# A change to a kernel

A Trainium2 kernel in raw Bass. Each change is traced through the code before it is run; then its result is given, and at the end why.

## The inputs

From the reference program:

~~~python
D_MODEL = 1024
BATCH = 1
SEQ = 512
DEPTH = 1
RWKV_HEAD_DIM = 64
RWKV_HEADS = D_MODEL // (2 * RWKV_HEAD_DIM)
RWKV_WIDTH = RWKV_HEADS * RWKV_HEAD_DIM
DECAY_LORA = 64
ICLR_LORA = 64
GATE_LORA = 128
GN_EPS = 64e-5
N_DIR = 2
DA_HEAD_DIM = 64
DA_HEADS = D_MODEL // (4 * DA_HEAD_DIM)
DA_V_DIM = 2 * DA_HEAD_DIM
DA_QK_WIDTH = DA_HEADS * 2 * DA_HEAD_DIM
DA_V_WIDTH = DA_HEADS * DA_V_DIM
SUBLN_EPS = 1e-5
Q_BLOCK = 128
ROPE_THETA = 500000.0
ROPE_DIM = DA_HEAD_DIM // 4
D_FF = 4 * D_MODEL
PLE_DIM = 256
N_BRANCH = 2
RMS_EPS = 1e-6
RWKV_COLS = 3 * RWKV_WIDTH + N_DIR * DECAY_LORA + N_DIR * ICLR_LORA + GATE_LORA
DA_COLS = 2 * DA_QK_WIDTH + DA_V_WIDTH
GATE_COLS = N_BRANCH * D_MODEL
IN_COLS = RWKV_COLS + DA_COLS + GATE_COLS
CTX_LEN = 256
GRID_W = 64
RET_HEADS = 4
RET_DK = 128
RET_DV = 128
RET_CHUNK = 128
RET_W = RET_HEADS * RET_DV
RET_SCALE = RET_DK ** -0.5
ATT_HEADS = 8
ATT_KV_HEADS = 2
ATT_GROUP = ATT_HEADS // ATT_KV_HEADS
ATT_HD = 64
EPS = 1e-6
def setup_inputs(seed=0):
    out = dict(first_inputs(seed))
    for name, value in second_inputs(seed + 1).items():
        if name != "x":
            out[name + "_2"] = value
    return out
def setup_inputs(seed=0):
    import zlib
    import numpy as np
    out = dict(_drawn_inputs(seed))
    spreads = {}
    factors = {'rwkv_w2': 8.0,
     'rwkv_a2': 7.043,
     'rwkv_k_k': 4.258,
     'rwkv_k_a': 3.56,
     'rwkv_ln_w': 4.355,
     'rwkv_ln_b': 8.0,
     'da_lk1': 5.232,
     'da_lq2': 5.833,
     'da_lk2': 8.0,
     'da_subln_w': 2.758,
     'norm_ple': 8.0,
     'c_ctx_2': 3.975,
     'norm1_g_2': 8.0,
     'norm2_g_2': 22.745,
     'ret_gn_g_2': 8.0,
     'q_norm_g_2': 8.0,
     'k_norm_g_2': 8.0,
     'final_norm_g_2': 7.596}
    for name, (base, spread) in spreads.items():
        noise = np.random.default_rng([zlib.crc32(name.encode()), seed]).standard_normal(out[name].shape)
        drawn = base * np.exp(spread * noise) if base else spread * noise
        out[name] = jnp.asarray(drawn.astype(out[name].dtype))
    for name, factor in factors.items():
        out[name] = (out[name] * factor).astype(out[name].dtype)
    return out
~~~

## The kernel

This version passes the check below. Parts that the changes do not touch are left out, as marked.

~~~python
from contextlib import ExitStack
import numpy as np
import concourse.bass as bass
from concourse import mybir
F32 = mybir.dt.float32
F32R = mybir.dt.float32r
ALU = mybir.AluOpType
ACT = mybir.ActivationFunctionType
AX_X = mybir.AxisListType.X
P = 128
D = 1024
T = 512
# ... lines 13 to 15 left out
RW = 512
RT = RW // P
CH = 64
NCH = T // CH
R_TILES = 15
# ... lines 21 to 31 left out
KEYS = TC + T
# ... lines 33 to 68 left out
    before = [lambda row, col: row < col, lambda row, col: row > col]
# ... lines 70 to 125 left out
MOD_PARTS = 6
# ... lines 127 to 132 left out
class Program:
    def __init__(self, nc, ctx, dram):
        self.nc, self.ctx, self.dram = nc, ctx, dram
        self.pair = [ctx.enter_context(nc.psum_tensor(f"pair{i}", [P, 1024], F32)) for i in range(4)]
        self.bank = [self.pair[i // 2][:, 512 * (i % 2):512 * (i % 2) + 512] for i in range(8)]
# ... lines 138 to 153 left out
    def sem(self, name):
        return self.ctx.enter_context(self.nc.semaphore(name))
# ... lines 156 to 161 left out
    def room(self, start, end):
        at = [self.room_start + 1024 * start]
# ... lines 164 to 222 left out
def gemm_block(pr, hi, lo, stages, first_ahead=(), pe_after=nothing, act_after=nothing, dve_after=nothing, sp_after=nothing,
# ... lines 224 to 226 left out
    pr.plan([stage.jobs[n] for stage, n in order])
    first, first_tile, tiles, end = pr.first_job, pr.first_tile, pr.taken - pr.first_tile, pr.taken
    behind()
    batches, at = [], 0
# ... lines 231 to 333 left out
        self.pr, self.Q, self.out_hi, self.out_lo = pr, Q, out_hi, out_lo
# ... lines 335 to 369 left out
        pr, nc, s, Q = self.pr, self.pr.nc, self.s, self.Q
# ... lines 371 to 421 left out
        pr, nc, s = self.pr, self.pr.nc, self.s
# ... lines 423 to 465 left out
        pr, nc, s, Q, small = self.pr, self.pr.nc, self.s, self.Q, self.small
# ... lines 467 to 493 left out
        pr, nc, s = self.pr, self.pr.nc, self.s
# ... lines 495 to 502 left out
            nc.vector.tensor_scalar(prob[:, 0, :], prob[:, 0, :], w[:, 4:5], None, ALU.mult).then_inc(s["scaled"], 1)
# ... lines 504 to 520 left out
        self.pr, self.jobs, self.Q, self.beside, self.norm, self.x_in, self.consts_in, self.rstd = (
            pr, jobs, Q, beside, norm, x_in, consts_in, rstd)
# ... lines 523 to 574 left out
class Shift(Stage):
    def __init__(self, pr, jobs, U, pad, beside, spill, rstd, gates, activations):
        self.pr, self.jobs, self.U, self.pad, self.beside, self.spill, self.rstd = pr, jobs, U, pad, beside, spill, rstd
        self.gates, self.activations = gates, activations
        self.scaled, self.own, self.added, self.zeroed = (pr.opening("shift_" + k) for k in ("scaled", "own", "added", "zeroed"))
# ... lines 580 to 583 left out
    def act(self, act, n, bank, done):
        pr, nc = self.pr, self.pr.nc
# ... lines 586 to 593 left out
        nc.scalar.mul(self.U(t), self.pad[:, n % 2, 1:T + 1], pr.c["own_weight"][:, t:t + 1]).then_inc(self.own, 1)
    def add(self, dve, n):
        pr, nc, pad, t = self.pr, self.pr.nc, self.pad, RWKV_ORDER[n]
        U = self.U(t)
        dve.wait_ge(self.own, n + 1)
        nc.vector.scalar_tensor_tensor(U, pad[:, n % 2, 0:T], pr.param("mu_prev")(t), U, ALU.mult, ALU.add).then_inc(self.added, 1)
        dve.wait_ge(self.added, 2 * n + 1)
        nc.vector.scalar_tensor_tensor(U, pad[:, n % 2, 2:T + 2], pr.param("mu_next")(t), U, ALU.mult, ALU.add).then_inc(self.added, 1)
# ... lines 602 to 622 left out
    def __init__(self, pr, x, x_hi=None, x_lo=None, gain=None):
        self.pr, self.x, self.gain, self.x_hi, self.x_lo = pr, x, gain, x_hi, x_lo
        self.use, self.split = pr.sum_uses, pr.sum_splits
# ... lines 626 to 634 left out
        pr, nc, u = self.pr, self.pr.nc, self.use
# ... lines 636 to 647 left out
        pr = self.pr
# ... lines 649 to 654 left out
        pr, nc, u = self.pr, self.pr.nc, self.use
# ... lines 656 to 667 left out
        pr, nc, u = self.pr, self.pr.nc, self.use
# ... lines 669 to 673 left out
        pr, nc, u = self.pr, self.pr.nc, self.use
# ... lines 675 to 677 left out
        pr, nc, u = self.pr, self.pr.nc, self.use
        act.wait_ge(pr.sum_done, u + 1)
        nc.scalar.activation(rstd, pr.bank[7], ACT.Ln, scale=1.0 / D, bias=pr.eps(0)).then_inc(pr.sum_log, 1)
    def finish_exp(self, act, rstd):
        pr, nc, u = self.pr, self.pr.nc, self.use
# ... lines 683 to 694 left out
        self.pr, self.x, self.rstd, self.out_gain, self.first = pr, x, rstd, out_gain, first
# ... lines 696 to 698 left out
        self.squared, self.added, self.summed, self.log, self.made = (
            lambda n: (pr.sum_squared, KT * u + n), lambda n: (pr.sum_added, (KT - 2) * u + n), lambda n: (pr.sum_done, u + n),
            lambda n: (pr.sum_log, u + n), lambda n: (pr.sum_rstd, u + n))
        self.scaled = pr.sem(f"{name}_scaled")
# ... lines 703 to 709 left out
        pr, nc = self.pr, self.pr.nc
# ... lines 711 to 723 left out
        pr, nc, cols = self.pr, self.pr.nc, self.cols(half)
# ... lines 725 to 729 left out
        pr, nc = self.pr, self.pr.nc
# ... lines 731 to 739 left out
        pr, nc, cols = self.pr, self.pr.nc, self.cols(half)
# ... lines 741 to 753 left out
class GainedSum(NormSum):
# ... lines 755 to 760 left out
    def act(self, act, k):
        pr, nc, u = self.pr, self.pr.nc, self.use
        if k == 0:
            for i in range(2):
                nc.scalar.copy(self.x_hi[:, :, 0, TC + i], self.shift).then_inc(self.shift_hi, 1)
# ... lines 766 to 772 left out
        pr, nc = self.pr, self.pr.nc
# ... lines 774 to 780 left out
        nc.vector.scalar_tensor_tensor(lo, x, self.gain(k), hi.bitcast(F32), ALU.mult, ALU.subtract).then_inc(pr.sum_lo, 1)
def split_parts(x_hi, x_lo, n):
    return [(x_hi[:, k, :], x_lo[:, k, :]) for k in range(n)]
# ... lines 784 to 790 stand in the diff
        self.pr, self.first, self.parts, self.rstd, self.w_hi, self.staged, self.spill = pr, first, parts, rstd, w_hi, staged, spill
        self.hi_made, self.lo_made, self.out, self.stored = (pr.sem("gate_" + k) for k in ("hi", "lo", "out", "stored"))
        self.back = [pr.sem(f"gate_back{i}") for i in range(2)]
        self.tiles, self.point_of, taken = [], {}, 0
        for point, n in enumerate(self.STEPS):
# ... lines 796 to 802 left out
    def low_point(self, j):
        at, pair = self.point_of[j] + 3, self.point_of[j] + 3 - self.start_of_pairs
# ... lines 805 to 816 left out
        pr, nc = self.pr, self.pr.nc
        for at in self.tiles[point]:
# ... lines 819 to 831 left out
    def high(self, act, j):
        pr = self.pr
# ... lines 834 to 836 left out
        pr.nc.scalar.copy(self.w_hi[:, j % 2, :], self.weight(j)).then_inc(self.hi_made, 1)
# ... lines 838 to 841 left out
        pr = self.pr
# ... lines 843 to 846 left out
        pr = self.pr
# ... lines 848 to 865 left out
def rwkv_block(pr, U, w_lora, room, spare, gates, back, room_free, earlier):
    nc, c = pr.nc, pr.c
    with ExitStack() as ctx:
# ... lines 869 to 876 left out
        dirs = []
        for d in range(2):
# ... lines 879 to 882 left out
            fixed = dict(
# ... lines 884 to 886 left out
                Phi=R[:, :, 0:64], Z=E, BhN=td("bhn", [P, TB, P]), KhN=td("khn", [P, TB, P]))
            ends = td("ends", [P, 2, NCH]) if d else None
            dirs.append([dict(fixed, pin=pin[:, j], ends=ends[:, j] if d else None, Rt=rkb[:, j, 0, :], Kt=rkb[:, j, 1, :], Bh=rkb[:, j, 2, :], RK=rkb[:, j, 0:2, :],
                              Kh=kh[:, j, :], Rb=kh[:, j, :], N=rkb[:, j, 1:3, :].rearrange("p a (q t) -> p (a q) t", t=P))
                         for j in range(2)])
# ... lines 892 to 903 stand in the diff
        def inc(a, d):
            return a["pin"][:, :, 1 - d:1 - d + CH]
        def chunks(x):
            return x.rearrange("p (n t) -> p n t", n=NCH)
        def decay_ends(a, d, cols):
            return a["ends"][:, cols].unsqueeze(2) if d else a["pin"][:, cols, CH:CH + 1]
# ... lines 910 to 913 left out
        def by_token(which, d):
            return which[:, d, :].unsqueeze(1).unsqueeze(1).to_broadcast([P, 2, TB, 64])
        def by_head(x):
            return x.rearrange("p (h b) t -> p h b t", h=2)
        ORDER = [list(range(NCH)), list(range(NCH))[::-1]]
        ZOUTS = 2 * (NCH - 2)
        FIXED = (8, 8, 0, 4, 4, 4, 4)
        heads = [(hh, b) for hh in range(2) for b in range(TB)]
        in_turn = [(b, hh) for b in range(TB) for hh in range(2)]
        rows64 = lambda h: slice(64 * h, 64 * h + 64)
        wide = lambda x: x.unsqueeze(1).to_broadcast([P, 8, 64])
        with nc.Block() as block:
            @block.sync
            def _(sp):
# ... lines 928 to 930 left out
                sp.wait_ge(s["exps"], 4 * RT)
                sp.wait_ge(s["bk"], 2 * RT)
                sp.wait_ge(s["scaled"], 8 * RT)
                sp.wait_ge(s["ksum"], RT)
# ... lines 935 to 942 left out
            def _(pe):
# ... lines 944 to 967 left out
                def prepare(p, slot):
                    if slot == 2:
                        pe.wait_ge(s["trout"], 6 * p)
# ... lines 971 to 975 left out
                    elif slot == 4:
                        lora(p, 1, LORA_BANKS[1][2:4])
                    elif slot == 5:
                        pe.wait_ge(s["sig"], 4 * p + 4)
                        values(p)
                def transposes(p, i):
                    if i % 3 == 0:
# ... lines 983 to 989 stand in the diff
                            pe.wait_ge(s["bout"], p)
                    if i >= 3:
                        pe.wait_ge(s["trout"], 6 * p + i - 2)
                    for b in range(TB):
                        last = nc.tensor.transpose(pr.bank[TR_BANKS[i]][:, b * P:(b + 1) * P],
                                                   dirs[d][p % 2][key][:, b * P:(b + 1) * P], c["ident"])
                    last.then_inc(s["tr"], 1)
                def gram(p, d, left):
                    a = dirs[d][p % 2]
                    for b in range(TB):
                        for cc in range(2):
                            cols = slice((2 * b + cc) * CH, (2 * b + cc + 1) * CH)
                            for hh in range(2):
                                at = 512 * hh + P * b
                                if left == "Bh" and d == 1:
                                    for part in range(2):
                                        last = nc.tensor.matmul(pr.pair[2][rows64(cc ^ part), at + 64 * part:at + 64 * part + 64],
                                                                a[left][rows64(hh), cols], a["RK"][rows64(hh), part, cols],
                                                                start=True, stop=True)
                                else:
                                    last = nc.tensor.matmul(pr.pair[3 - d][rows64(cc), at:at + P].rearrange("p (a t) -> p a t", a=2),
                                                            a[left][rows64(hh), cols], a["RK"][rows64(hh), :, cols], start=True, stop=True)
                    last.then_inc(s["gram"], 1)
                def gram_l(p, d):
# ... lines 1014 to 1020 stand in the diff
                        n = ORDER[d][m]
                        tokens = slice(CH * n, CH * n + CH)
                        for hh in range(2):
                            half = hh ^ d
                            last = nc.tensor.matmul(pr.bank[1 - half][rows64(hh), tokens], a["Z"][rows64(half), n, :],
                                                    a["Rb"][rows64(half), tokens], start=False, stop=True, skip_group_check=True)
# ... lines 1027 to 1039 left out
                def beside(p, slot):
# ... lines 1041 to 1047 left out
                    if slot == 7:
                        pe.wait_ge(s["vout"], min(p + 2, RT))
                        pe.wait_ge(s["bonus"], p + 1)
                        nc.tensor.matmul(pr.bank[2], c["head_ones"], ks, start=True, stop=True).then_inc(s["bsum"], 1)
# ... lines 1052 to 1054 left out
                    gates.pe(pe, 11 + i)
                for d in range(2):
                    gram_l(0, d)
# ... lines 1058 to 1065 stand in the diff
                            if p == 0:
# ... lines 1067 to 1072 stand in the diff
                                                                a["X"][rows64(r), q, :], start=True, stop=True)
                                last.then_inc(s["m1"], 1)
                        else:
                            pe.wait_ge(s["xout"], 2 * (4 * p + lev - 1))
                            for q in range(8):
                                for d, a in both(p):
                                    for r in range(2):
                                        last = nc.tensor.matmul(pr.bank[d][rows64(r ^ d), q * 64:(q + 1) * 64], a["Lc"][rows64(r), q, :],
# ... lines 1081 to 1111 left out
                    pe.wait_ge(s["trout"], 6 * (p + 1))
# ... lines 1113 to 1121 left out
                    for d, a in both(p):
                        pe.wait_ge(s["nout"], 2 * p + d + 1)
                        out = pr.pair[2 - 2 * d]
                        for b, hh in in_turn:
                            q, h, there = hh * TB + b, rows64(hh), rows64(hh ^ d)
                            for cc in range(2):
                                at = 512 * cc + 64 * b
                                nc.tensor.matmul(out[there, at:at + 64], a["N"][rows64(cc), q, 64:128], a["BhN"][rows64(cc), b, h],
                                                 start=True, stop=True)
                        for b in range(TB):
                            for part in range(2):
                                for hh in range(2):
                                    q, h, there = hh * TB + b, rows64(hh), rows64(hh ^ d)
                                    for cc in range(2):
                                        at, r = 512 * cc + 256 + 64 * b, rows64(cc)
# ... lines 1137 to 1140 left out
                    for d, a in both(p):
                        for b, hh in in_turn:
                            for cc in range(2):
                                at = 512 * cc + 256 * d + 64 * b
                                last = nc.tensor.matmul(pr.pair[3][rows64(hh), at:at + 64], a["N"][rows64(cc), hh * TB + b, 64:128],
                                                        a["A1"][rows64(cc), hh * TB + b, :], start=True, stop=True)
                        last.then_inc(s["rb"], 1)
                    gates.pe(pe, point + 12)
                    fixed_parts = [(b, hh, d, a, k) for b in range(TB) for d, a in both(p) for k in range(2) for hh in range(2)]
                    for i in range(NCH - 1):
                        for d, a in both(p):
                            at = ORDER[d][i]
                            if i == 0:
                                pe.wait_ge(s["phiout"], 2 * p + d + 1)
# ... lines 1155 to 1164 stand in the diff
                        if i == 2:
                            pe.wait_ge(s["rbout"], 2 * p + 2)
                        for m in {0: (), 1: (), 2: (0, 1, 2)}.get(i, (i,)):
                            read_out(p, m)
                        for b, hh, d, a, k in fixed_parts[sum(FIXED[:i]):sum(FIXED[:i + 1])]:
                            q, h = hh * TB + b, rows64(hh)
                            for cc in range(2):
                                r = rows64(cc)
                                left, right = ((vN[r, b, h], a["A2"]), (a["N"][r, q, 0:64], a["A1"]))[k]
                                at = CH * (2 * b + cc)
# ... lines 1175 to 1187 stand in the diff
            @block.scalar
            def _(act):
                def squares(p):
# ... lines 1191 to 1193 left out
                    nc.scalar.activation(rinv, U[:, 4 + p, :], ACT.Square, scale=pr.param("k_k")(p)).then_inc(s["kksq"], 1)
                    nc.scalar.mul(kk[:, :], U[:, 4 + p, :], pr.param("k_k")(p)).then_inc(s["kkr"], 1)
# ... lines 1196 to 1201 left out
                def sigmoids(p, m):
                    key, prm = (("sg", "w0"), ("aa", "a0"))[m]
                    if p:
                        act.wait_ge(s["scaled"], 8 * p)
                        act.wait_ge(s["ksum"], p)
# ... lines 1207 to 1210 left out
                def values(p):
                    act.wait_ge(s["vtr"], p + 1)
                    nc.scalar.copy(v_tokens[:, p % 2], pr.bank[2].rearrange("p (b t) -> p b t", b=TB)).then_inc(s["vout"], 1)
# ... lines 1214 to 1219 left out
                def exps(p, d):
                    a = dirs[d][p % 2]
                    act.wait_ge(s["cum"], 2 * p + d + 1)
                    if p >= 2:
                        act.wait_ge(s["zout"], ZOUTS * (p - 1))
# ... lines 1225 to 1243 left out
                def prepare(p, slot):
# ... lines 1245 to 1251 left out
                    elif slot == 6:
                        factor_exp(p)
                    elif slot == 7:
                        for d in range(2):
                            key_rate(p, d)
                    elif slot == 8:
# ... lines 1258 to 1272 stand in the diff
                        nc.scalar.copy(dst, src).then_inc(s["trout"], 1)
                def beside(p, slot):
                    if p + 1 < RT:
                        prepare(p + 1, slot)
                    if slot == 7:
                        for d, a in both(p):
                            act.wait_ge(s["mv"], 2 * p + d + 1)
                            nc.scalar.copy(a["R"][:, :, 0:64], pr.bank[6 - 2 * d].rearrange("p (q t) -> p q t", q=8)).then_inc(s["mvout"], 1)
# ... lines 1281 to 1286 left out
                for p, point in enumerate(pair_points):
                    for lev in range(1, 5):
# ... lines 1289 to 1291 left out
                        for d, a in both(p):
                            act.wait_ge(s["px"], 2 * u + d + 1)
                            nc.scalar.copy(flat(a["X"][:, :, :]), pr.bank[d]).then_inc(s["xout"], 1)
# ... lines 1295 to 1298 left out
                    for d, a in both(p):
                        act.wait_ge(s["y5"], 2 * p + d + 1)
                        nc.scalar.copy(flat(a["Y64"][:, :, :]), pr.bank[d]).then_inc(s["y64"], 1)
                    gates.act(act, point + 9)
                    for d, a in both(p):
                        act.wait_ge(s["n"], 2 * p + d + 1)
                        act.wait_ge(s["gram"], 4 * (p + 1))
                        nc.scalar.mul(a["N"], pr.pair[2 + d][:, :].rearrange("p (q t) -> p q t", q=8), -1.0).then_inc(s["nout"], 1)
                    for i in range(10, 14):
# ... lines 1308 to 1318 stand in the diff
                def back(d):
                    return slice(None, None, -1) if d else slice(None)
# ... lines 1321 to 1323 left out
                def decay_sums(p, d):
                    a = dirs[d][p % 2]
# ... lines 1326 to 1330 left out
                def key_rates(p, d):
# ... lines 1332 to 1338 left out
                    nc.vector.tensor_tensor(a["sg"], a["sg"], U[:, 4 + p, :], ALU.mult).then_inc(s["prep"], 1)
# ... lines 1340 to 1348 left out
                def scaled(p, d):
# ... lines 1350 to 1353 left out
                    nc.vector.tensor_tensor(chunks(a["Kt"]), chunks(kk[:, :]), ex(a, d), ALU.mult).then_inc(s["scaled"], 1)
                    nc.vector.tensor_tensor(a["Kh"], a["sg"], a["pinv"], ALU.mult).then_inc(s["scaled"], 1)
                    nc.vector.tensor_tensor(a["Bh"], a["aa"], a["pinv"], ALU.mult).then_inc(s["scaled"], 1)
                def ends_across(p):
                    a = dirs[1][p % 2]
                    for h in range(2):
                        nc.vector.tensor_copy(a["ends"][rows64(1 - h), :], a["pin"][rows64(h), :, 0]).then_inc(s["ends"], 1)
                def key_sum(p):
                    (_, a0), (_, a1) = both(p)
                    if p:
                        dve.wait_ge(s["bsum"], p)
                    nc.vector.tensor_tensor(ks, a0["sg"], a1["sg"], ALU.add).then_inc(s["ksum"], 1)
                    dve.wait_ge(s["ksum"], p + 1)
                    nc.vector.scalar_tensor_tensor(ks, ks, pr.param("r_k")(p), U[:, p, :], ALU.mult, ALU.mult)\
                        .then_inc(s["bonus"], 1)
# ... lines 1369 to 1388 left out
                def bonus(p):
                    dve.wait_ge(s["bsum"], p + 1)
                    nc.vector.tensor_tensor(U[:, 4 + p, :], pr.bank[2], U[:, 8 + p, :], ALU.mult).then_inc(s["bout"], 1)
                def masked(p, d):
                    a = dirs[d][p % 2]
                    dve.wait_ge(s["gram"], 4 * p + d + 1)
                    nc.vector.tensor_tensor(by_head(a["Lc"][:, :, :]), gram_part(d, 1), by_token(strict, d), ALU.mult).then_inc(s["li"], 1)
                def added(p, d):
                    a = dirs[d][p % 2]
                    dve.wait_ge(s["li"], 4 * p + 2 * d + 1)
                    nc.vector.tensor_tensor(a["Lc"][:, :, :], a["Lc"][:, :, :], wide(c["ident64"]), ALU.add).then_inc(s["li"], 1)
# ... lines 1400 to 1410 left out
                def beside(p, lev):
# ... lines 1412 to 1420 left out
                    elif lev == 3:
                        by_kh(p, 1)
                        if more:
                            decay_sums(p + 1, 0)
# ... lines 1425 to 1430 stand in the diff
                                key_rates(p + 1, d)
                            keys(p + 1)
                        bonus(p)
# ... lines 1434 to 1437 left out
                for d in range(2):
                    for j in range(2):
                        nc.vector.memset(dirs[d][j]["pin"][:, :, (CH if d else 0):(CH if d else 0) + 1], 1.0).then_inc(s["ones"], 1)
# ... lines 1441 to 1446 left out
                for p, point in enumerate(pair_points):
# ... lines 1448 to 1467 left out
                    for d, a in both(p):
                        dve.wait_ge(s["pp"], 2 * p + d + 1)
                        if d:
                            dve.wait_ge(s["ends"], 2 * p + 2)
                        nc.vector.memset(a["Z"][:, ORDER[d][0], :], 0.0).then_inc(s["zero"], 1)
# ... lines 1473 to 1477 left out
                        for cc in range(2):
                            lo_b, hi_b = (0, 4 if cc == 0 else 3) if d == 0 else (0 if cc == 1 else 1, 4)
                            step = 1 if d == 0 else -1
                            slots = a["Z"][:, 2 * lo_b + cc + step:2 * (hi_b - 1) + cc + step + 1:2, :]
                            ends = decay_ends(a, d, slice(2 * lo_b + cc, 2 * (hi_b - 1) + cc + 1, 2))
                            psi = halves[:, cc, 256:512].rearrange("p (b t) -> p b t", b=TB)
                            nc.vector.tensor_tensor(slots, psi[:, lo_b:hi_b, :], ends.to_broadcast([P, hi_b - lo_b, 64]), ALU.mult)\
# ... lines 1485 to 1487 left out
                    for i in range(NCH - 1):
                        for d, a in both(p) if i else ():
                            at, nxt = ORDER[d][i], ORDER[d][i + 1]
# ... lines 1491 to 1508 stand in the diff
                            order = "p (b cc t) -> p cc b t"
                            for d, a in both(p):
                                out, r, more = (x.rearrange(order, b=TB, cc=2) if i < 2 else heads_of(pr.pair[3], 256 * d)
                                                for i, x in enumerate((a["Rb"], a["Rt"], None)))
                                if d == 0:
                                    nc.vector.tensor_tensor(out, r, more, ALU.add).then_inc(s["rbout"], 1)
# ... lines 1515 to 1522 stand in the diff
                        added(p + 1, 1)
                        first_factors(p + 1, 1)
        return s
class GroupedAttention:
    def __init__(self, pr, A, B, out_hi, out_lo, room, spare):
        self.pr, self.A, self.B, self.out_hi, self.out_lo = pr, A, B, out_hi, out_lo
# ... lines 1529 to 1561 left out
        pr, nc, c, s = self.pr, self.pr.nc, self.pr.c, self.s
# ... lines 1563 to 1587 left out
    def act_values(self, act):
        pr, nc, s = self.pr, self.pr.nc, self.s
        act.wait_ge(s["vtr"], 1)
        nc.scalar.copy(self.vN[:, 0:CTX_T, :], pr.bank[5][:, 0:TC].rearrange("p (k t) -> p k t", k=CTX_T)).then_inc(s["vout"], 1)
        nc.scalar.copy(self.vN[:, CTX_T:KEY_T, :], pr.bank[3].rearrange("p (k t) -> p k t", k=TB)).then_inc(s["vout"], 1)
# ... lines 1593 to 1605 left out
        pr, nc, s = self.pr, self.pr.nc, self.s
# ... lines 1607 to 1630 left out
    def pe_steps(self, pe, steps, last_head, result_out):
        pr, nc, c, s = self.pr, self.pr.nc, self.pr.c, self.s
        N = len(self.steps)
        for n in steps:
# ... lines 1635 to 1666 left out
            if 1 <= n <= N:
                m = n - 1
                for g in range(2):
# ... lines 1670 to 1675 left out
                    for k in range(KEY_T):
                        at = KEYS * g + k * P
                        last = nc.tensor.transpose(pr.bank[4 + at // 512][:, at % 512:at % 512 + P], self.prob[:, m % 2, g, k * P:(k + 1) * P], c["ident"])
                    last.then_inc(s["tr"], 1)
    def act_steps(self, act, last_head, cast):
        pr, nc, c, s = self.pr, self.pr.nc, self.pr.c, self.s
        N = len(self.steps)
        for n in range(N + 2):
# ... lines 1684 to 1693 left out
            if n >= 2 and (n - 2) % TB == TB - 1:
                i = (n - 2) // TB
                act.wait_ge(s["pv"], n - 1)
                nc.scalar.copy(self.out_hi[:, i, :], pr.bank[7]).then_inc(s["hi"], 1)
            if 1 <= n <= N:
# ... lines 1699 to 1701 left out
                for part in range(2):
                    act.wait_ge(s["tr"], 2 * m + part + 1)
                    nc.scalar.copy(self.probT[:, m % 2, 1024 * part:1024 * part + 512], pr.bank[4 + 2 * part]).then_inc(s["tra"], 1)
            last_head(n)
    def dve_steps(self, dve, last_head, low):
        pr, nc, c, s = self.pr, self.pr.nc, self.pr.c, self.s
        N = len(self.steps)
# ... lines 1709 to 1742 left out
class Decays:
# ... lines 1744 to 1747 left out
        self.pr, self.V = pr, V
# ... lines 1749 to 1755 left out
    def load(self, sp, in2):
# ... lines 1757 to 1760 left out
        for dst, key in ((self.ctx_steps, "ctx_steps"), (self.rel, "rel"), (self.steps, "steps")):
            sp.dma_start(dst[:, :, :], self.pr.dram[key].rearrange("p (a t) -> p a t", a=2)).then_inc(self.landed, 16)
# ... lines 1763 to 1821 left out
        nc, both = self.pr.nc, self.strip[:, h % 2, 384:512]
# ... lines 1823 to 1826 left out
def second_attention(pr, V, W, A, B, a_hi, a_lo, o, sq, decays, low, high, room, spare):
# ... lines 1828 to 1830 left out
    if True:
# ... lines 1832 to 1836 left out
        S = t("scores", [P, 2, TB, T])
        state = t("state", [P, 2, P])
        rstd = decays.turned
        s = pr.stage_sems_kept("rt_", ("tr", "trout", "kcd", "state", "stateout", "e2", "dq", "score", "sout", "o", "oout", "mean", "centred", "sq", "var", "log", "rstd",
              "silu", "y", "hi", "lo"))
        grouped = GroupedAttention(pr, A, B, a_hi[:, 4:8, :], a_lo[:, 4:8, :], room, spare)
        if True:
# ... lines 1844 to 1977 left out
            def dve_work(dve, low):
# ... lines 1979 to 2010 left out
                for h in range(H):
# ... lines 2012 to 2015 left out
                    for i in range(TB):
# ... lines 2017 to 2020 left out
                        at = 384 - P * i
# ... lines 2022 to 2045 left out
class RwkvOut:
    def __init__(self, pr, U, u_gate, g2, rstd, y_hi, y_lo):
        self.pr, self.U, self.u_gate, self.g2, self.rstd, self.y_hi, self.y_lo = pr, U, u_gate, g2, rstd, y_hi, y_lo
# ... lines 2049 to 2053 left out
    def pe(self, pe, n):
        pr, nc, U = self.pr, self.pr.nc, self.U
# ... lines 2056 to 2074 left out
    def act(self, act, n):
        pr, nc, U = self.pr, self.pr.nc, self.U
# ... lines 2077 to 2091 left out
    def dve(self, dve, n):
        pr, nc, U = self.pr, self.pr.nc, self.U
# ... lines 2094 to 2113 left out
        self.pr, self.jobs, self.G, self.gates, self.o_back, self.beside, self.load = pr, jobs, G, gates, o_back, beside, load
        self.sigmoid, self.scaled = pr.sem("merge_sig"), pr.sem("merge_da")
# ... lines 2116 to 2140 left out
        self.pr, self.jobs, self.G, self.da, self.m_hi, self.m_lo = pr, jobs, G, da, m_hi, m_lo
        self.scaled, self.summed, self.hi, self.lo = (pr.sem("merge_" + k) for k in ("rwkv", "sum", "hi", "lo"))
# ... lines 2143 to 2174 left out
    def __init__(self, pr, name, x, moving, norm, gate=None, x_in=None, ready_sem=None):
        self.pr, self.x, self.norm, self.gate, self.x_in, self.ready_sem = pr, x, norm, gate, x_in, ready_sem
        self.jobs = [Job(pr.taken + n, moving) for n in range(KT)]
        self.added = pr.sem(name + "_out")
# ... lines 2179 to 2214 left out
class Modulation:
    def __init__(self, pr, cc, spread, room):
        self.pr, self.cc, self.spread = pr, cc, spread
# ... lines 2218 to 2223 left out
        self.added, self.transposed, self.summed, self.reduced, self.made = (
            pr.sem("mod_" + k) for k in ("added", "transposed", "summed", "reduced", "made"))
# ... lines 2226 to 2260 left out
    def reduce(self, pe, combo):
# ... lines 2262 to 2264 left out
        at = MOD_PARTS * KT * row + KT * part
# ... lines 2266 to 2271 left out
        pr, nc = self.pr, self.pr.nc
# ... lines 2273 to 2289 left out
class FeedForward(Stage):
    halved = 0
    def __init__(self, pr, name, x, moving, f_hi, f_lo, relu, sq, norm, gate=None, modulation=None, mod_from=None, of=None, beside=None):
        self.beside, self.early = beside, nothing
        self.pr, self.x, self.f_hi, self.f_lo, self.relu, self.sq = pr, x, f_hi, f_lo, relu, sq
        self.norm, self.gate, self.modulation, self.mod_from, self.of = norm, gate, modulation, mod_from, of
        self.relu_made, self.sq_made, self.hi, self.lo, self.added = (pr.sem(f"{name}_{k}") for k in ("relu", "sq", "hi", "lo", "added"))
# ... lines 2297 to 2308 left out
        if modulation is not None:
            for part, row in modulation.combos:
                step = modulation.steps.index((part, KT - 1, row))
# ... lines 2312 to 2409 left out
        self.pr, self.x, self.sq, self.rstd, self.hi, self.lo = pr, x, sq, rstd, hi, lo
        (self.landed, self.squared, self.added, self.summed, self.log, self.rstd_made, self.y_made, self.hi_made, self.lo_made) = (
            pr.sem("ctx_" + k) for k in ("in", "sq", "acc", "sum", "log", "rstd", "y", "hi", "lo"))
# ... lines 2413 to 2451 left out
        self.pr, self.x, self.of, self.modulation, self.context = pr, x, of, modulation, context
        self.p_raw, self.p_hi, self.p_lo, self.sig, self.acc2 = p_raw, p_hi, p_lo, sig, acc2
        self.jobs = [Job(pr.taken + n, moving if n % 2 == 0 else split_parts(p_hi, p_lo, 2)) for n in range(2 * KT)]
        (self.p_in, self.p_hi_made, self.p_lo_made, self.gate, self.sigmoid, self.mul, self.added, self.sq, self.acc2_made) = (
            pr.sem("ple_" + k) for k in ("in", "hi", "lo", "gate", "sig", "mul", "add", "sq", "acc2"))
# ... lines 2457 to 2709 left out
def bass_two_blocks(nc, dram, out):
    with ExitStack() as ctx:
# ... lines 2712 to 2735 left out
        U = pr.tile("rwkv_in", [P, R_TILES - 1, T], F32, ctx, side="right")
# ... lines 2737 to 2961 left out
~~~

## The check

Each version is built for the chip and then run in the instruction-level simulator with its race detector on. The run must end, and the outputs must be finite and agree with the reference within bounds. A version can fail by a data race, a semaphore race, a deadlock, NaN or inf, wrong values, a read of memory that it has not written, or a refusal by the build. The simulator fills memory that was never written with NaN and refuses most reads of bytes that still belong to an earlier tile.

## Change 1, to the kernel above

~~~diff
--- before.py
+++ after.py
@@ -784,7 +784,7 @@
 class Gates:
     JOBS = 16
     STEPS = [4, 4, 0] + [2, 3, 3, 0] * 2 + [1, 0, 1, 0, 1, 0, 1, 1, 3]
-    STEPS = STEPS + (RT - 1) * [0, 1, 0, 1, 1, 1, 1, 1, 2, 2, 2, 2, 2, 0, 2, 0, 2, 0, 2, 0, 2]
+    STEPS = STEPS + (RT - 1) * [0, 1, 0, 1, 1, 1, 1, 1, 2, 2, 2, 2, 2, 0, 2, 0, 0, 2, 0, 2, 2]
     STEPS = STEPS + [0, 1, 1, 2, 2, 2, 0, 2, 2, 2, 1, 1, 0, 0, 2, 0, 2, 0, 2, 2, 0]
     PAIR = 21
     def __init__(self, pr, first, parts, rstd, w_hi, staged, spill):
@@ -892,12 +892,17 @@
         both = lambda p: [(d, dirs[d][p % 2]) for d in range(2)]
         flat = lambda x: x.rearrange("p q t -> p (q t)")
         TR_BANKS = (6, 7, 2, 6, 7, 2)
+        TURNED = ((0, "Kt"), (0, "Bh"), (0, "Kh"), (1, "Bh"), (1, "Kh"), (1, "Kt"))
+        LATE = 4
+        def step_out(d, i):
+            at = 64 * (i % 4)
+            return pr.bank[4 + d][:, at:at + 64] if i < LATE else pr.bank[2][:, 256 * d + at:256 * d + at + 64]
         LORA_BANKS = ((2, 7, 5, 6), (2, 7, 6, 2))
         pair_points = [gates.start_of_pairs + gates.PAIR * p for p in range(RT)]
         names = ("const", "kkr", "kksq", "kksum", "kkmax", "kklog", "rinv", "kk", "lora", "sig", "ones", "rate", "prep", "cum", "bk", "exps",
                  "vtr", "vout", "tr", "trout", "gram", "a1", "a2", "m", "li", "y0", "x0", "m1", "eout", "px", "xout", "yt",
                  "y5", "y64", "mv", "mvout", "n", "nout", "pp", "phiout", "psiout",
-                 "rb", "rbout", "ends", "yhalf", "step", "zout", "y", "yo", "ksum", "bonus", "bsum", "bout", "scaled", "zero")
+                 "rb", "rbout", "ends", "ysum", "step", "zout", "y", "yo", "ksum", "bonus", "bsum", "bout", "scaled", "zero")
         s = pr.stage_sems("rw_", names)
         def ex(a, d):
             return a["pin"][:, :, d:d + CH]
@@ -983,7 +988,7 @@
                         pe.wait_ge(s["scaled"], 8 * p + 4 * (1 + i // 3))
                     if i == 0 and p:
                         pe.wait_ge(s["rbout"], 2 * p)
-                    d, key = i // 3, ("Kt", "Bh", "Kh")[i % 3]
+                    d, key = TURNED[i]
                     if i == 2:
                         pe.wait_ge(s["vout"], p + 1)
                         if p:
@@ -1014,7 +1019,7 @@
                     if d == 0:
                         pe.wait_ge(s["trout"], 6 * p + 5)
                     elif p:
-                        pe.wait_ge(s["zout"], ZOUTS * p)
+                        pe.wait_ge(s["zout"], ZOUTS * p - 2 * (NCH - 1 - LATE))
                     gram(p, d, "Bh")
                 def read_out(p, m):
                     for d, a in both(p):
@@ -1058,8 +1063,6 @@
                     gates.pe(pe, 17 + d)
                 gates.pe(pe, 19)
                 for p, point in enumerate(pair_points):
-                    if p:
-                        pe.wait_ge(s["yo"], p)
                     for lev in range(1, 6):
                         u = 5 * p + lev - 1
                         if lev == 1:
@@ -1067,6 +1070,8 @@
                                 pe.wait_ge(gates.out, 3)
                             for d, a in both(p):
                                 pe.wait_ge(s["x0"], 2 * p + d + 1)
+                                if p:
+                                    pe.wait_ge(s["yo"], 2 * p - 1 + d)
                                 for q in range(8):
                                     for r in range(2):
                                         last = nc.tensor.matmul(pr.bank[d][rows64(r), q * 64:(q + 1) * 64], a["Lc"][rows64(r), q, :],
@@ -1155,10 +1160,15 @@
                                 pe.wait_ge(s["zero"], 2 * p + d + 1)
                                 pe.wait_ge(s["psiout"], 4 * p + 2 * d + 2)
                                 continue
+                            if i == LATE and d == 0:
+                                if p + 1 < RT:
+                                    pe.wait_ge(s["trout"], 6 * (p + 2))
+                                else:
+                                    pe.wait_ge(s["bout"], p + 1)
                             if i > 1:
                                 pe.wait_ge(s["zout"], ZOUTS * p + 2 * (i - 2) + d + 1)
                             for hh in range(2):
-                                last = nc.tensor.matmul(pr.bank[4 + d][rows64(hh), (i % 4) * 64:(i % 4 + 1) * 64],
+                                last = nc.tensor.matmul(step_out(d, i)[rows64(hh), :],
                                                         a["Phi"][rows64(hh), 4 * (at % 2) + at // 2, :], a["Z"][rows64(hh), at, :],
                                                         start=True, stop=True)
                             last.then_inc(s["step"], 1)
@@ -1175,13 +1185,11 @@
                                 last = nc.tensor.matmul(pr.bank[1 - cc][h, at:at + CH], left, right[r, q, :],
                                                         start=(b == 0 and d == 0 and k == 0), stop=False, skip_group_check=True)
                         gates.pe(pe, point + 13 + i)
-                        if i in (1, 2, 3) and p + 1 < RT:
-                            transposes(p + 1, 2 * i - 2)
-                            transposes(p + 1, 2 * i - 1)
-                        if i == 4 and p + 1 < RT:
-                            gram_l(p + 1, 0)
-                    if p + 1 < RT:
-                        gram_l(p + 1, 1)
+                        if i in (1, 2) and p + 1 < RT:
+                            for j in range(3):
+                                transposes(p + 1, 3 * i - 3 + j)
+                        if i in (3, 5) and p + 1 < RT:
+                            gram_l(p + 1, i // 5)
                     pe.wait_ge(s["zout"], ZOUTS * (p + 1))
                     read_out(p, NCH - 1).then_inc(s["y"], 1)
                     gates.pe(pe, point + 20)
@@ -1258,15 +1266,15 @@
                         for d in range(2):
                             exps(p, d)
                 def transposed(p, i):
-                    a = dirs[i // 3][p % 2]
-                    key = ("KtN", "BhN", "KhN")[i % 3]
+                    d, key = TURNED[i]
+                    a, key = dirs[d][p % 2], key + "N"
                     act.wait_ge(s["tr"], 6 * p + i + 1)
                     bank = pr.bank[TR_BANKS[i]]
                     if key == "KtN":
                         dst, src = by_head(a["R"])[:, :, :, 64:128], bank.rearrange("p (b hh t) -> p hh b t", b=TB, hh=2)
                     else:
                         dst, src = a[key][:, :, :], bank.rearrange("p (b t) -> p b t", b=TB)
-                    if i == 3:
+                    if (d, key) == (1, "KtN"):
                         nc.scalar.copy(dst[64:128], src[0:64])
                         nc.scalar.copy(dst[0:64], src[64:128]).then_inc(s["trout"], 1)
                     else:
@@ -1308,11 +1316,14 @@
                         gates.act(act, point + i)
                     for i in range(6):
                         gates.act(act, point + 14 + i)
-                        if i < 3 and p + 1 < RT:
-                            transposed(p + 1, 2 * i)
-                            transposed(p + 1, 2 * i + 1)
+                        if i < 2 and p + 1 < RT:
+                            for j in range(3):
+                                transposed(p + 1, 3 * i + j)
                     act.wait_ge(s["y"], p + 1)
-                    nc.scalar.copy(U[:, p, :], pr.bank[0]).then_inc(s["yhalf"], 1)
+                    act.wait_ge(s["bout"], p + 1)
+                    nc.scalar.copy(U[:, p, :], pr.bank[0]).then_inc(s["yo"], 1)
+                    if p + 1 < RT:
+                        nc.scalar.copy(U[:, 8 + p, :], pr.bank[1]).then_inc(s["yo"], 1)
                     gates.act(act, point + 20)
             @block.vector
             def _(dve):
@@ -1425,6 +1436,9 @@
                     elif lev == 4:
                         if more:
                             decay_sums(p + 1, 1)
+                        if p:
+                            dve.wait_ge(s["yo"], 2 * p)
+                            nc.vector.tensor_tensor(U[:, p - 1, :], U[:, p - 1, :], U[:, 7 + p, :], ALU.add).then_inc(s["ysum"], 1)
                     else:
                         if more:
                             for d in range(2):
@@ -1491,18 +1505,18 @@
                             dve.wait_ge(s["step"], ZOUTS * p + 2 * (i - 1) + d + 1)
                             if i == 1:
                                 dve.wait_ge(s["psiout"], 4 * p + 2 * d + 2)
-                            nc.vector.scalar_tensor_tensor(a["Z"][:, nxt, :], pr.bank[4 + d][:, (i % 4) * 64:(i % 4 + 1) * 64],
+                            nc.vector.scalar_tensor_tensor(a["Z"][:, nxt, :], step_out(d, i),
                                                            decay_ends(a, d, slice(at, at + 1))[:, 0, :], a["Z"][:, nxt, :],
                                                            ALU.mult, ALU.add).then_inc(s["zout"], 1)
                         gates.dve(dve, point + 13 + i)
                         if p + 1 < RT:
                             if i == 1:
                                 key_sum(p + 1)
+                            elif i == 3:
+                                masked(p + 1, 0)
                             elif i == 4:
-                                masked(p + 1, 0)
+                                added(p + 1, 0)
                             elif i == 5:
-                                added(p + 1, 0)
-                            elif i == 6:
                                 first_factors(p + 1, 0)
                         if i == 0:
                             dve.wait_ge(s["rb"], 2 * p + 2)
@@ -1515,8 +1529,9 @@
                                 else:
                                     nc.vector.tensor_tensor(out[64:128], r[0:64], more[0:64], ALU.add)
                                     nc.vector.tensor_tensor(out[0:64], r[64:128], more[64:128], ALU.add).then_inc(s["rbout"], 1)
-                    dve.wait_ge(s["yhalf"], p + 1)
-                    nc.vector.tensor_tensor(U[:, p, :], U[:, p, :], pr.bank[1], ALU.add).then_inc(s["yo"], 1)
+                    if p + 1 == RT:
+                        dve.wait_ge(s["yo"], 2 * p + 1)
+                        nc.vector.tensor_tensor(U[:, p, :], U[:, p, :], pr.bank[1], ALU.add).then_inc(s["ysum"], 1)
                     gates.dve(dve, point + 20)
                     if p + 1 < RT:
                         masked(p + 1, 1)
~~~

### Trace

1. Hunks in order.
- `STEPS`: the middle row moves one 2 from index 16 to 17, one from 18 to 19, and clears index 18.
- `TURNED`, `LATE = 4`, `step_out`: steps with i < 4 stay in bank 4+d; i = 4, 5, 6 go to bank 2 at column 256*d + 64*(i%4). Semaphore `yhalf` becomes `ysum`.
- `transposes`: the d=1 keys become Bh, Kh, Kt over banks 6, 7, 2.
- `gram_l` d=1: the wait becomes `ZOUTS * p - 6`.
- PE: the `yo` wait moves into level 1, per d. There is a new wait at i == LATE. Transposes move to i = 1, 2; the Bh grams move to i = 3, 5.
- ACT: `transposed` follows `TURNED`, three per slot. Copies of banks 0 and 1 go to U[p] and U[8+p], each incrementing `yo`.
- DVE: the y sum moves to lev 4 of the next pair, `step_out` is read, `masked`, `added` and `first_factors` come one slot earlier, and the tail add runs only for the last pair.

2. `STEPS` row. Both rows have 21 entries and sum to 24 (6 + 10 + 8), so `PAIR = 21` and the totals hold. The bodies of the gate points are left out. PE, ACT and DVE still call their printed points in order, with PE calling point+14 before transposes 0..2 and ACT calling its point+14 before copying them.

3. Transposes. For pair p+1, i=0 in bank 6 waits `rbout` 2(p+1), which releases pair 3. i=2 in bank 2 waits `vout` and `bout`. i=3, 4, 5 wait `trout` 6(p+1)+1, +2, +3, the earlier copies out of banks 6, 7, 2. ACT uses the same `TURNED`, and the half-swapping copy is selected by `(d, key) == (1, "KtN")`, now i=5. Does a reader of R start on a lower count? The printed wait before the later uses is `trout` 6*(p+1) for the current pair, which covers all six. Closed.

4. Grams. `gram_l(p+1, 0)` at i=3 writes pair 3 after `trout` 6(p+1)+5, so banks 6 and 7 are both copied out. `gram_l(p+1, 1)` at i=5 writes banks 4 and 5. Its wait is 12(p+1) - 6 = 12p+6. `zout` gains two per i from 1 to 6, so 12p+6 means i = 1, 2, 3 of both directions are read. Later steps are not in banks 4 and 5. `gram` order stays d=0 then d=1, matching `4 * p + d + 1` in `masked`. Closed.

5. Is there a deadlock at i=4? PE waits `trout` 6(p+2). For p=0 that is 12. ACT reaches it through transposes issued by PE at i=1 and i=2, before the wait. DVE after its i=3 steps waits `gram` 4(p+1)+1, which PE issues at the end of i=3, having needed only `zout` up to 12p+4. For p=3 the wait is `bout` 4, made by `bonus(3)` at lev 5, before the chain. No cycle appears in the printed lines. The inner waits of `first_factors` are left out.

6. The y path. For p=0, `yo` becomes 1 after bank 0 is copied and 2 after bank 1. Level 1 of p=1 waits 2p-1+d = 1 for bank 0 and 2 for bank 1. For p=3 the waits are 5 and 6, matching three pairs of increments. ACT overwrites U[8+p] after `bout` p+1, so `bonus(p)` has read it. DVE at lev 4 of p=1 waits `yo` 2 and adds U[8] to U[0]. The last pair has `yo` = 7 after the bank 0 copy, and DVE waits 2*3+1 = 7. Closed inside the block; uses by callers are left out.

7. Bank 2 against its former owners. Before i=4 the wait covers the transposes of p+1 (i=2 and i=5 use bank 2). `bonus(p)` is covered through the `bout` wait in transpose i=2, or directly for p=3. After the chain, PE waits `zout` 12(p+1) before `read_out(p, NCH - 1)`, so later bank 2 writers follow every DVE read. Closed at both ends.

8. Bank 2 within the chain. Both directions now share one bank. Is PE's write for one direction ordered with DVE's read for the other? Take p=3, i=4; the base is 12p = 36.
- PE d=0 writes columns 0:64 and makes `step` 43.
- PE d=1 waits `zout` 36 + 4 + 2 = 42, then writes columns 256:320.
- DVE makes `zout` 42 with i=3, d=1. No `masked` follows for the last pair; apart from the gate point, its next chain work is i=4, d=0, which waits `step` 43 and reads bank 2 columns 0:64.
Neither the d=1 write nor the d=0 read waits on the other: the read needs 43 and not 44, and the write needs 42 and not 43.

9. Next trip, i=5. PE d=0 waits `zout` 36 + 6 + 1 = 43, the completion of DVE i=4, d=0, and writes bank 2 columns 64:128. DVE i=4, d=1 waits `step` 44 and reads columns 256:320. `zout` 43 releases PE at the moment DVE turns to the d=1 read. The read makes `zout` 44, which PE d=0 does not wait for. i=6 repeats it, and pairs 0 to 2 have the same missing waits; their `masked` and `added` calls shift the timing only.

10. Do disjoint columns or quadrants save it? `rows64(hh)` with hh = 0, 1 writes all 128 partitions and DVE reads all 128. The Trainium skill's PSUM page says a TensorE write and a VectorE read of the same bank and quadrant at once collide even at disjoint columns, with no arbitration, and asks for a semaphore guard by bank and quadrant. The old layout met this: step i of d in bank 4+d waited for the read of step i-1 of the same d, and the other direction had another bank. The printed `rb` lines are similar: both directions share pair 3, and DVE waits `rb` 2p+2 before reading either.

11. Could values be wrong without that? The column ranges 0:192 and 256:448 are disjoint. Each step is a start=True product with no accumulation across steps, so clearing written-bits loses no sum. The bytes themselves are ordered, and only the bank is shared without order.

12. Weighing. Counts, key order, buffer reuse and the y path close on printed lines. The remaining fault is bank 2 in steps 8 and 9: PE writes and DVE reads of one bank with no semaphore between them, for i = 4, 5, 6 of every pair. The missing order is certain; whether the two accesses overlap in time, or the detector judges by bank, is less so. The forecast is a PSUM bank conflict, first possible in pair 0 at i=4 or 5.

Verdict before the run: it fails with a data race (chance of passing: 37 in 100).

### Result

The version failed with a data race.

~~~text
PsumBankConflict: PSUM bank conflict (core 0): DVE READ(pair1) and the earlier PE WRITE(pair1) both use PSUM bank 2, partitions 0-31, and nothing orders them: the earlier instruction is PE instruction #1683 and engine DVE is only synchronized with PE instructions through #1682.
Prior Instruction I-3042 :  PE Matmult wait:S[rw_zout]>=6 out=[dt.float32@pair1_set+256:[[1024, 64], [1, 64]]] in=[dt.float32@rw_e1_set+192:[[512, 64], [1, 64]], dt.float32@rw_right1_set+640:[[1024, 64], [1, 64]]] start_tensor_calc=True stop_tensor_calc=True tile_size=(64, 64) tile_position=(0, 0) 
Current Instruction I-6302 : DVE TensorScalarPtr wait:S[rw_step]>=7 out=[dt.float32@rw_e0_set+320:[[512, 128], [1, 64]]] in=[dt.float32@pair1_set:[[1024, 128], [1, 64]], dt.float32@rw_pin0_set+324:[[1040, 128], [1, 1]], dt.float32@rw_e0_set+320:[[512, 128], [1, 64]]] op0=AluOpType.mult reverse0=False op1=AluOpType.add reverse1=False apply_transpose=False is_tensor_scalar_addr=False is_scalar_tensor_tensor=True is_tensor_tensor_scan=False negate_second_output=False  update:S[rw_zout]++1
~~~

## Trying a fix

Steps 8 and 9 found this fault. In pair 0 at i = 4, the PE d=1 write at pair1+256 waits `rw_zout` 6, while the DVE d=0 read at pair1 waits only `rw_step` 7. Both directions' writes must precede either read, and both reads the next writes.

~~~diff
--- before.py
+++ after.py
@@ -1167,5 +1167,5 @@
                                     pe.wait_ge(s["bout"], p + 1)
                             if i > 1:
-                                pe.wait_ge(s["zout"], ZOUTS * p + 2 * (i - 2) + d + 1)
+                                pe.wait_ge(s["zout"], ZOUTS * p + 2 * (i - 2) + (2 if i > LATE else d + 1))
                             for hh in range(2):
                                 last = nc.tensor.matmul(step_out(d, i)[rows64(hh), :],
@@ -1503,5 +1503,5 @@
                         for d, a in both(p) if i else ():
                             at, nxt = ORDER[d][i], ORDER[d][i + 1]
-                            dve.wait_ge(s["step"], ZOUTS * p + 2 * (i - 1) + d + 1)
+                            dve.wait_ge(s["step"], ZOUTS * p + 2 * (i - 1) + (2 if i >= LATE else d + 1))
                             if i == 1:
                                 dve.wait_ge(s["psiout"], 4 * p + 2 * d + 2)
~~~

At i = 4, DVE waits `step` 8 in pair 0, after both writes; at i = 5, PE waits `zout` 8, after both reads. The same turns order i = 6. PE needs only `zout` 6 for its second write at i = 4, so DVE's higher wait adds no cycle. The remaining risk is a second fault behind this one, such as left-out gate points, `first_factors` or readers of `yo` whose final count changed. Chance of passing: 82 in 100.

The patched version passed the check.

The run confirms that the whole change passes with both waits, though it was not run on a chip. The patch cures the fault: at i = 4, 5, 6 writes and reads of bank 2 take turns. It gives up the overlap of one direction's product with the other's read there. "Both directions' writes must precede either read" is too strong: strict alternation by direction would also do. Neither wait was tested alone.

## Why change 1 failed

The deciding rule, in the message and in the Trainium skill's PSUM page, is order by bank and quadrant, not by column. In the kernel before the change, `pr.bank[4 + d]` gave each direction its own bank, and the `zout` wait ordered step i behind the read of step i-1 there.

By that page a chip raises `PSUM_COLLISION` when such accesses overlap, and the read may return wrong data. Overlap here is possible; no chip run shows it.

The trace in hindsight. Steps 8 to 10 decided it. The result settles step 12's doubt whether the detector judges by bank: it does, with disjoint columns. It also fixes the first place as i = 4. The reverse case in step 9 was not reported; the patched version orders it too, so no run shows it alone. Steps 2, 5 and 6 rested partly on left-out bodies (gate points, `first_factors`, callers). The patched version keeps the `STEPS` row, the `TURNED` list, the earlier grams and the `yo` path and passes, which bears out their closing as far as this check reaches. It also bears out step 11 on the values.

To carry over. When a change moves outputs of two interleaved chains into one PSUM bank, check that accesses by different engines to the same 32-partition quadrant of it are ordered, even at different columns. Here that means each PE write against the other chain's DVE reads, whichever of the two comes first.
